# A change to a kernel

A Trainium2 kernel in raw Bass. Each change is traced through the code before it is run; then its result is given, and at the end why.

## The inputs

From the reference program:

~~~python
D_MODEL = 1024
BATCH = 1
SEQ = 1024
DEPTH = 2
GRID_W = 64
CTX_LEN = 256
HEAD_DIM = 64
A_HEADS = 6
A_KV_HEADS = 2
A_GROUP = A_HEADS // A_KV_HEADS
WINDOW = 128
B_HEADS = 4
B_QK_DIM = 32
B_V_DIM = 2 * B_QK_DIM
C_HEADS = 6
C_Q_RANK = 256
C_KV_RANK = 128
C_NOPE = 64
C_ROPE = 32
C_V = 64
MIX_WIDTH = A_HEADS * HEAD_DIM + B_HEADS * B_V_DIM + C_HEADS * C_V
D_FF = 2816
Q_BLOCK = 128
ROPE_BASE = 10000.0
NORM_EPS = 1e-6
NEG_INF = -1e30
A_SCALE = HEAD_DIM ** -0.5
B_SCALE = B_QK_DIM ** -0.5
C_SCALE = (C_NOPE + C_ROPE) ** -0.5
IN_SPLITS = (A_HEADS * HEAD_DIM, A_KV_HEADS * HEAD_DIM, A_KV_HEADS * HEAD_DIM,
             B_HEADS * 2 * B_QK_DIM, B_HEADS * 2 * B_QK_DIM, B_HEADS * B_V_DIM,
             C_Q_RANK, C_KV_RANK, C_ROPE)
D_IN = (A_HEADS * HEAD_DIM + 2 * A_KV_HEADS * HEAD_DIM + 2 * B_HEADS * 2 * B_QK_DIM
        + B_HEADS * B_V_DIM + C_Q_RANK + C_KV_RANK + C_ROPE)
kernel_name = "hybrid_dit_parallel_head_groups"
~~~

The reference program's inputs, by name, type and shape:

~~~text
x: float32 [1, 1024, 1024]
c: float32 [1, 1024]
ctx: float32 [1, 256, 1024]
c_ctx: float32 [1024]
w_ada: float32 [2, 1024, 6144]
b_ada: float32 [2, 6144]
g_pre_mix: float32 [2, 1024]
g_post_mix: float32 [2, 1024]
w_in: float32 [2, 1024, 1824]
win_sink: float32 [2, 6]
diff_lambda_q1: float32 [2, 32]
diff_lambda_k1: float32 [2, 32]
diff_lambda_q2: float32 [2, 32]
diff_lambda_k2: float32 [2, 32]
diff_sub_norm: float32 [2, 64]
mla_q_norm: float32 [2, 256]
mla_w_q_up: float32 [2, 256, 576]
mla_kv_norm: float32 [2, 128]
mla_w_kv_up: float32 [2, 128, 768]
w_out: float32 [2, 1024, 1024]
g_pre_ffn: float32 [2, 1024]
g_post_ffn: float32 [2, 1024]
w_gate: float32 [2, 1024, 2816]
w_up: float32 [2, 1024, 2816]
w_down: float32 [2, 2816, 1024]
~~~

## The kernel

This version passes the check below. Parts that the changes do not touch are left out, as marked.

~~~python
from contextlib import ExitStack
import math
import numpy as np
import concourse.bass as bass
from concourse import mybir
from concourse.alu_op_type import AluOpType as ALU
F32 = mybir.dt.float32
F32R = mybir.dt.float32r
BF16 = mybir.dt.bfloat16
ACT = mybir.ActivationFunctionType
AX_X = mybir.AxisListType.X
P = 128
BANK = 512
D = 1024
KT = D // P
SEQ, CTX = 1024, 256
TX, TC = SEQ // P, CTX // P
TT = TX + TC
TOK = SEQ + CTX
DEPTH = 2
GRID_W = 64
EPS = 1e-6
NEG = -1e30
D_IN = 1824
QR, KVR = 256, 128
QUP, KVUP = 576, 768
VW = 768
DFF = 2816
FT = DFF // P
A_SCALE, B_SCALE, C_SCALE = 64 ** -0.5, 32 ** -0.5, 96 ** -0.5
IN_AQ, IN_AV, IN_BQ, IN_BV, IN_CQ, IN_CKV, IN_KR = 0, 512, 640, 1152, 1408, 1664, 1792
IN_BANKS = (0, 512, 1024, 1408, D_IN)
PJ_CQ, PJ_CKV, PJ_KR, PJ_END = (3 * BANK + c - IN_CQ for c in (IN_CQ, IN_CKV, IN_KR, D_IN))
R_AQ, R_AK, R_BQ, R_BK, R_CQ, R_CN, R_KR, R_ALL = 0, 384, 512, 768, 1024, 1600, 1984, 2048
V_A, V_B, V_C = 0, 128, 384
def lam_init(l):
    return 0.8 - 0.6 * math.exp(-0.3 * l)
def raw(ap):
    return ap.bitcast(F32)
def heads_of(ap, heads):
    return ap.rearrange("p (h e) -> p h e", h=heads)
class Scope:
    def __init__(self, nc, ctx, tag):
        self.nc, self.ctx, self.tag = nc, ctx, tag
        self.sems = []
        ctx.callback(self.close)
    def close(self):
        if self.sems:
            self.nc.clear_and_free_semaphores(self.sems)
            self.nc.all_engine_barrier()
    def sb(self, name, shape, dt=F32):
        return self.ctx.enter_context(self.nc.sbuf_tensor(f"{self.tag}_{name}", shape, dt))
    def ps(self, name, shape, dt=F32):
        return self.ctx.enter_context(self.nc.psum_tensor(f"{self.tag}_{name}", shape, dt))
    def sem(self, name):
        self.sems.append(self.nc.alloc_semaphore(f"{self.tag}_{name}"))
        return self.sems[-1]
def three_pass(pe, out, w_hi, w_lo, m_hi, m_lo, first, last):
    pe.matmul(out, w_hi, m_hi, start=first, stop=False)
    pe.matmul(out, w_hi, m_lo, start=False, stop=False)
    return pe.matmul(out, w_lo, m_hi, start=False, stop=last)
def modulation(nc, t, dr, keep):
    NCH = 6 * D // BANK
    RING = 4
    with ExitStack() as ctx:
# ... lines 66 to 89 left out
        NVEC = 13
        @block.sync
        def _(sp):
# ... lines 93 to 104 left out
            for l in range(DEPTH):
                for j in range(2):
                    sp.dma_start(dr["gate"][l, j], gpost[:, l, j, :]).then_inc(stored, 16)
            sp.wait_ge(ones_done, 1)
            sp.dma_start(dr["ones"], raw(ones[:])).then_inc(stored, 16)
            sp.wait_ge(stored, 16 * (2 * DEPTH + 1))
        @block.gpsimd
        def _(pool):
            pool.memset(raw(ones[:]), 1.0).then_inc(ones_done, 1)
            pool.memset(keep["ident"][:], 0.0).then_inc(consts_done, 1)
            pool.memset(keep["identb"][:], 0.0).then_inc(consts_done, 1)
# ... lines 116 to 149 left out
        def _(act):
            act.wait_ge(cols_loaded, 32)
            act.activation(sT[:], cT[:], ACT.Silu).then_inc(silu_done, 1)
            act.wait_ge(lam_dots, 2 * DEPTH)
            act.activation(lame[:], lamd[:], ACT.Exp).then_inc(lam_exp, 1)
# ... lines 155 to 175 left out
        def _(dve):
# ... lines 177 to 187 left out
            for l in range(DEPTH):
                for j, part in enumerate((2, 5)):
                    dve.tensor_tensor(gpost[:, l, j, :], rows[:, l, part * D:(part + 1) * D], gpost[:, l, j, :],
                                      ALU.mult).then_inc(own, 1)
# ... lines 192 to 206 left out
def split_weights(nc, tag, pieces, ring_cols):
    RING = 4
    with ExitStack() as ctx:
# ... lines 210 to 214 left out
        def slot(i, n):
            return ring[:, i % RING, 0:n]
        @block.sync
        def _(sp):
            for i, (src, hi, lo) in enumerate(pieces):
                if i >= RING:
                    sp.wait_ge(lo_done, i - RING + 1)
                sp.dma_start(slot(i, hi.shape[-1]), src).then_inc(loaded[i % RING], 16)
        @block.scalar
        def _(act):
            for i, (src, hi, lo) in enumerate(pieces):
                act.wait_ge(loaded[i % RING], 16 * (i // RING + 1))
                act.copy(hi, slot(i, hi.shape[-1])).then_inc(hi_done, 1)
        @block.vector
        def _(dve):
            for i, (src, hi, lo) in enumerate(pieces):
                dve.wait_ge(hi_done, i + 1)
                dve.wait_ge(loaded[i % RING], 16 * (i // RING + 1))
                dve.tensor_tensor(lo, slot(i, hi.shape[-1]), raw(hi), ALU.subtract).then_inc(lo_done, 1)
def project(nc, t, dr, keep, l):
    with ExitStack() as outer:
# ... lines 236 to 243 left out
        with ExitStack() as ctx:
# ... lines 245 to 249 left out
            R = s.sb("R", [P, R_ALL])
# ... lines 251 to 265 left out
            S = {n: s.sem(n) for n in names.split()}
            block = ctx.enter_context(nc.Block())
            def src(i):
                if l == 0:
                    return t["x"][0, i * P:(i + 1) * P, :] if i < TX else t["ctx"][0, (i - TX) * P:(i - TX + 1) * P, :]
                return dr["x"][i * P:(i + 1) * P, :]
            def store(sp, i):
                store_turned(sp, i, 0)
                sp.wait_ge(S["v_hi"], 3 * (i + 1))
                sp.wait_ge(S["v_lo"], 3 * (i + 1))
                for j, v in enumerate((V_hi, V_lo)):
                    sp.dma_start(dr["V"][j, i * P:(i + 1) * P, :], raw(v[:])).then_inc(S["v_stored"], 16)
                store_turned(sp, i, 1)
            def store_turned(sp, i, half):
                sp.wait_ge(S["t_hi"], 4 * i + 2 * half + 2)
                sp.wait_ge(S["t_lo"], 4 * i + 2 * half + 2)
                for j, v in enumerate((T_hi, T_lo)):
                    sp.dma_start(dr["T"][j, half * D:(half + 1) * D, i * P:(i + 1) * P
                                         ].rearrange("(b p) n -> p b n", p=P),
                                 raw(v[:, 8 * half:8 * half + 8])).then_inc(S[f"t_stored{half}"], 16)
            @block.sync
            def _(sp):
                sp.dma_start(rot64[:], t["rot64"]).then_inc(S["rot_loaded"], 16)
                sp.dma_start(rot32[:], t["rot32"]).then_inc(S["rot_loaded"], 16)
                for i in range(3):
                    sp.dma_start(xt[:, i, :], src(i)).then_inc(x_loaded[i], 16)
                for i in range(TT):
                    if i + 3 < TT:
                        sp.wait_ge(S["h_lo"], i + 1)
                        sp.dma_start(xt[:, i % 3, :], src(i + 3)).then_inc(x_loaded[i % 3], 16)
                    store(sp, i)
                sp.wait_ge(S["t_stored0"], 32 * TT)
                sp.wait_ge(S["t_stored1"], 32 * TT)
# ... lines 299 to 302 left out
                def rsqrt(cols, i, divs):
                    nonlocal own
                    b = i % 2
                    for c, n in zip(cols, divs):
                        pool.tensor_scalar(ms[:, b, c:c + 1], ss[:, b, c:c + 1], 1.0 / n, EPS, ALU.mult, ALU.add
                                           ).then_inc(S["pool_own"], 1)
                        own += 1
                    pool.wait_ge(S["pool_own"], own)
                    lo, hi = cols[0], cols[-1] + 1
                    return pool.tensor_tensor(rs[:, b, lo:hi], ms[:, b, lo:hi],
                                              keep["mhalf"][:, 0:hi - lo], ALU.pow)
                def x_rms(i):
                    pool.wait_ge(S["x_squared"], i + 1)
                    if i >= 2:
                        pool.wait_ge(S["x_normed"], i - 1)
                    rsqrt([0], i, [D]).then_inc(S["x_rms"], 1)
# ... lines 319 to 328 left out
                def x_norm(i):
                    b = i % 2
                    act.wait_ge(x_loaded[i % 3], 16 * (i // 3 + 1))
                    if i >= 2:
                        act.wait_ge(S["x_rms"], i - 1)
                    act.activation(junk[:], xt[:, i % 3, :], ACT.Square, accum_out=ss[:, b, 0:1]
                                   ).then_inc(S["x_squared"], 1)
                    act.wait_ge(S["x_rms"], i + 1)
                    act.activation(xt[:, i % 3, :], xt[:, i % 3, :], ACT.Copy, scale=rs[:, b, 0:1]
                                   ).then_inc(S["x_normed"], 1)
                def h_split(i):
                    act.wait_ge(S["h_full"], i + 1)
                    if i >= 2:
                        act.wait_ge(S["proj_done"], 4 * (i - 1))
                    act.copy(hT_hi[:, i % 2].rearrange("p k n -> p (k n)"), xt[:, i % 3, :]).then_inc(S["h_hi"], 1)
                def r_split(i, g, bank):
                    act.wait_ge(S["r_turned"], 4 * i + g + 1)
                    if g % 2 == 0 and i >= 1:
                        act.wait_ge(S[f"t_stored{g // 2}"], 32 * i)
                    act.copy(T_hi[:, 4 * g:4 * g + 4].rearrange("p b n -> p (b n)"), bank).then_inc(S["t_hi"], 1)
# ... lines 349 to 394 left out
                def h_turn(i):
                    pe.wait_ge(S["x_normed"], i + 1)
                    if i >= 1:
                        pe.wait_ge(S["h_full"], i)
                    if i >= 2:
                        pe.wait_ge(S["kv_read_act"], i - 1)
                        pe.wait_ge(S["v_hi"], 3 * (i - 1))
                        pe.wait_ge(S["v_lo"], 3 * (i - 1))
                    for k in range(KT):
                        mm = pe.transpose(pt[:, k * P:(k + 1) * P], xt[:, i % 3, k * P:(k + 1) * P], keep["ident"][:])
                    mm.then_inc(S["h_turned"], 1)
# ... lines 406 to 419 left out
                def r_turn(i, g, bank):
                    for b in range(4):
                        c = (4 * g + b) * P
                        mm = pe.transpose(bank[:, b * P:(b + 1) * P], R[:, c:c + P], keep["ident"][:])
                    mm.then_inc(S["r_turned"], 1)
# ... lines 425 to 473 left out
            def _(dve):
                linked = 0
                def link(ins):
                    nonlocal linked
                    linked += 1
                    ins.then_inc(S["dve_own"], 1)
                    dve.wait_ge(S["dve_own"], linked)
                def h_full(i):
                    dve.wait_ge(S["h_turned"], i + 1)
                    c = 0 if i < TX else 1
                    for k in range(KT):
                        ins = dve.tensor_scalar(xt[:, i % 3, k * P:(k + 1) * P], pt[:, k * P:(k + 1) * P],
                                                keep["modT"][:, l, 1, k, c:c + 1], keep["modT"][:, l, 0, k, c:c + 1],
                                                ALU.mult, ALU.add)
                    ins.then_inc(S["h_full"], 1)
                def h_lo(i):
                    dve.wait_ge(S["h_hi"], i + 1)
                    dve.wait_ge(S["h_full"], i + 1)
                    if i >= 2:
                        dve.wait_ge(S["proj_done"], 4 * (i - 1))
                    dve.tensor_tensor(hT_lo[:, i % 2].rearrange("p k n -> p (k n)"), xt[:, i % 3, :],
                                      raw(hT_hi[:, i % 2].rearrange("p k n -> p (k n)")), ALU.subtract
                                      ).then_inc(S["h_lo"], 1)
                turn_used = None
                def place(dst, src_ap, heads, dim, tables, i, done):
                    nonlocal turn_used
                    if i >= TX:
                        dve.tensor_copy(dst, src_ap).then_inc(done, 1)
                        return
                    if turn_used is not None:
                        dve.wait_ge(*turn_used)
                    turn_used = (done, i + 1)
# ... lines 506 to 510 left out
                    for z in range(2):
                        dve.tensor_tensor(tv[:, :, :, z, :], sv[:, :, :, 1 - z, :],
                                          sin[:, :, z, :].unsqueeze(1).to_broadcast([P, heads, 2, q]), ALU.mult)
                    link(dve.tensor_tensor(dst, src_ap, cos, ALU.mult))
                    dve.tensor_tensor(dst, dst, turn[:, 0:heads * dim].rearrange("p (h e) -> p h e", h=heads),
                                      ALU.add).then_inc(done, 1)
                def values_lo(i, part, src_ap, dst, hi):
                    dve.wait_ge(S["v_hi"], 3 * i + part + 1)
                    if i >= 1 and part == 0:
                        dve.wait_ge(S["v_stored"], 32 * i)
                    dve.tensor_tensor(dst, src_ap, raw(hi), ALU.subtract).then_inc(S["v_lo"], 1)
                def r_lo(i, g, bank):
                    dve.wait_ge(S["t_hi"], 4 * i + g + 1)
                    if g % 2 == 0 and i >= 1:
                        dve.wait_ge(S[f"t_stored{g // 2}"], 32 * i)
                    dve.tensor_tensor(T_lo[:, 4 * g:4 * g + 4].rearrange("p b n -> p (b n)"), bank,
                                      raw(T_hi[:, 4 * g:4 * g + 4].rearrange("p b n -> p (b n)")), ALU.subtract
                                      ).then_inc(S["t_lo"], 1)
                def latent(i, step):
                    if step == 0:
# ... lines 531 to 539 left out
                        dve.tensor_tensor(cT_lo[:].rearrange("p k n -> p (k n)"), cn[:],
                                          raw(cT_hi[:].rearrange("p k n -> p (k n)")), ALU.subtract
                                          ).then_inc(S["c_lo"], 1)
                        r_lo(i, 0, pt[:, BANK:2 * BANK])
# ... lines 544 to 594 left out
def attention_plan(l):
    order = [("C", 0), ("A", 0), ("C", 1), ("B", 0), ("B", 1), ("C", 2), ("A", 1), ("C", 3), ("B", 2), ("B", 3),
             ("C", 4), ("B", 4), ("B", 5), ("C", 5), ("B", 6), ("B", 7)]
    units = [(kind, i, {"A": i, "B": 2 + i // 2, "C": 6 + i}[kind]) for kind, i in order]
    queries = TT if l < DEPTH - 1 else TX
    ctx_keys = list(range(TX, TT))
    steps, chunks, maxima, bounds = [], [], [], []
    for u, (kind, _, _) in enumerate(units):
        first = len(steps)
        if kind == "A":
            for q in range(queries):
                near = [] if q >= TX else [(k, m) for k, m in ((q - 1, "above"), (q, None), (q + 1, "below"))
                                           if 0 <= k < TX]
                for k, m in near + [(k, None) for k in ctx_keys]:
                    steps.append((u, len(chunks), k, m))
                chunks.append((u, q, 1, len(steps) - 1))
            rows = [(q, h) for h in range(3) for q in range(queries)]
            parts = (0,)
        else:
            for q, n in ((0, 4), (4, 4)) + (((TX, TC),) if queries > TX else ()):
                for k in (range(TT) if q < TX else ctx_keys):
                    steps.append((u, len(chunks), k, None))
                chunks.append((u, q, n, len(steps) - 1))
            rows = [(q, 0) for q in range(queries)]
            parts = (0, 1)
        tiles = []
        for j in range(0, len(rows), 2):
            tiles.append((2, rows[j:j + 2]))
            tiles += [(part, [row]) for row in rows[j:j + 2] if row[0] < TX for part in parts]
        maxima.append(tiles)
        bounds.append((first, len(steps)))
    return units, steps, chunks, maxima, bounds, queries
def attend(nc, t, dr, keep, l):
    units, steps, chunks, maxima, bounds, queries = attention_plan(l)
    G, LAG, RING, SRING = len(steps), 4, 6, 3
    NORM, SQUARE, MEAN, ROOT, FINAL, HI2, LO2, STORE = (LAG + x for x in (1, 2, 5, 6, 7, 8, 9, 10))
    HI1, LO1 = LAG + 2, LAG + 3
    TAIL = STORE + 1
    ends = {c[3]: n for n, c in enumerate(chunks)}
    starts = {b[0]: u for u, b in enumerate(bounds)}
    SCALE = {"A": A_SCALE, "B": B_SCALE, "C": C_SCALE}
    two_maps = [units[c[0]][0] == "B" for c in chunks]
    kept = [units[c[0]][0] == "B" and units[c[0]][1] % 2 == 0 for c in chunks]
    order = [sum(not k for k in kept[:n]) for n in range(len(chunks))]
    second = [n for n in range(len(chunks)) if two_maps[n] and not kept[n]]
    nth_second = {n: j for j, n in enumerate(second)}
    max_base = [sum(len(m) for m in maxima[:u]) for u in range(len(units))]
    TURN = 4
    jobs = [(-1, "tile", 0, j) for j in range(len(maxima[0]))] + [(-1, "turn", 0, 0)]
    for u in range(1, len(units)):
        a, b = bounds[u - 1][0] + 2, bounds[u - 1][1] - 10
        if units[u][0] == "B" and units[u][1] % 2 == 1:
            a, b = bounds[u - 2][1] - 10, bounds[u - 1][0] + 7
        elif units[u][0] == "B":
            b -= 2
        at = [a + j * (b - a) // len(maxima[u]) for j in range(len(maxima[u]))]
        jobs += [(g, "tile", u, j) for j, g in enumerate(at)] + [(at[-1] + TURN, "turn", u, 0)]
    jobs += [(e + MEAN, "mean", n, 0) for e, n in ends.items() if n in nth_second]
    jobs.sort(key=lambda job: job[0])
    jobs_at, bank_free = {}, []
    for x, (g, what, u, j) in enumerate(jobs):
        jobs_at.setdefault(g, []).append((what, u, j, x))
        bank_free.append({"tile": lambda: ("mx_read", max_base[u] + j + 1), "turn": lambda: ("mneg_done", u + 1),
                          "mean": lambda: ("ln_read", nth_second[u] + 1)}[what]())
    mean_bank = {job[1]: x % 3 for g in jobs_at for job in jobs_at[g] for x in job[3:] if job[0] == "mean"}
    before_slot = lambda g, lag: [n for e, n in ends.items() if e == g - lag]
    nth_a = [sum(x[0] == "A" for x in units[:u]) for u in range(len(units))]
    nth_a_chunk = [sum(units[c[0]][0] == "A" for c in chunks[:n]) for n in range(len(chunks))]
    v_load = [len({x[2] for x in units[:u + 1]}) - 1 for u in range(len(units))]
    with ExitStack() as ctx:
        s = Scope(nc, ctx, f"at{l}")
        WB = [s.sb(f"W{b}", [P, 4, TOK], F32R) for b in range(3)]
        WA = s.sb("WA", [P, 8, TOK], F32R)
        Vh = [s.sb(f"Vh{b}", [P, TT, P], F32R) for b in range(2)]
        Vl = [s.sb(f"Vl{b}", [P, TT, P], F32R) for b in range(2)]
        E = s.sb("E", [P, RING, BANK])
        H, L = s.sb("H", [P, RING, BANK], F32R), s.sb("L", [P, RING, BANK], F32R)
# ... lines 672 to 680 left out
        osq, orn = s.sb("osq", [64, 2, BANK]), s.sb("orn", [64, BANK])
        o_hi, o_lo = s.sb("o_hi", [64, 2, BANK], F32R), s.sb("o_lo", [64, 2, BANK], F32R)
        sc = s.ps("sc", [P, SRING, BANK])
        av = s.ps("av", [P, 2, BANK])
        mx = s.ps("mx", [P, 3, BANK])
        qk_loaded = [s.sem(f"qk_loaded{b}") for b in range(4)]
        v_loaded = [s.sem(f"v_loaded{b}") for b in range(2)]
        o_stored = [s.sem(f"o_stored{b}") for b in range(2)]
        names = ("s_done e_done h_done l_done av_done chunk_done o_done sink_done mx_done mx_read mcol_done mt_done "
                 "mneg_done mrow_loaded consts_done dve_own o_squared mean_done ln_read rn_done o_final o_hi_done "
                 "o_lo_done log_done rec_done")
        S = {n: s.sem(n) for n in names.split()}
        block = ctx.enter_context(nc.Block())
        NLOAD = 7
        rows_loaded = [16 * sum(3 if x[0] == "A" else 1 for x in units[:u + 1]) for u in range(len(units))]
        def rows_of(u):
            return queries * (3 if units[u][0] == "A" else 1)
        def mcol_view(u):
            return mcol[:, u % 2, 0:rows_of(u)].rearrange("p (h q) -> p h q", q=queries)
        def width(n):
            return 3 * P if units[chunks[n][0]][0] == "A" else chunks[n][2] * P
        slot = [3 if x[0] == "A" else (u - nth_a[u]) % 3 for u, x in enumerate(units)]
        W = [WA if b == 3 else WB[b] for b in slot]
        holders = [[x for x in range(u) if slot[x] == slot[u]] for u in range(len(units))]
        def use(u):
            return len(holders[u]) + 1
        @block.sync
        def _(sp):
            T, V, ones = dr["T"], dr["V"], dr["ones"]
            def load(u):
                kind, i, v = units[u]
                w, sem = W[u], qk_loaded[slot[u]]
                if holders[u]:
                    sp.wait_ge(S["s_done"], bounds[holders[u][-1]][1])
                    if kind == "A":
                        sp.wait_ge(S["sink_done"], 3 * nth_a[u])
                if kind == "A":
                    q = [T[j, R_AQ + 192 * i:R_AQ + 192 * (i + 1), :].rearrange("(h p) n -> p h n", h=3)
                         for j in range(2)]
                    k = [T[j, R_AK + 64 * i:R_AK + 64 * (i + 1), :] for j in range(2)]
                    moves = [(w[0:64, 0:3, :], q[0]), (w[64:128, 0:3, :], q[0]), (w[0:64, 6, :], k[0]),
                             (w[64:128, 6, :], k[1]), (w[0:64, 3:6, :], q[1]), (w[0:64, 7, :], k[0]),
                             (w[64:65, 7, :], ones)]
                elif kind == "B":
                    q = [T[j, R_BQ + 32 * i:R_BQ + 32 * (i + 1), :] for j in range(2)]
                    k = [T[j, R_BK + 32 * i:R_BK + 32 * (i + 1), :] for j in range(2)]
                    moves = [(w[0:32, 0, :], q[0]), (w[32:64, 0, :], q[0]), (w[64:96, 0, :], q[1]),
                             (w[0:32, 1, :], k[0]), (w[32:64, 1, :], k[1]), (w[64:96, 1, :], k[0]),
                             (w[96:97, 1, :], ones)]
                else:
                    q = [T[j, R_CQ + 96 * i:R_CQ + 96 * (i + 1), :] for j in range(2)]
                    k = [T[j, R_CN + 64 * i:R_CN + 64 * (i + 1), :] for j in range(2)]
                    kr = [T[j, R_KR:R_KR + 32, :] for j in range(2)]
                    moves = [(w[0:96, 0, :], q[0]), (w[0:96, 2, :], q[1]), (w[0:64, 1, :], k[0]),
                             (w[64:96, 1, :], kr[0]), (w[96:97, 1, :], ones), (w[0:64, 3, :], k[1]),
                             (w[64:96, 3, :], kr[1])]
                for at, (dst, src) in enumerate(moves):
                    if u == 1 and at == 4:
                        sp.wait_ge(S["mrow_loaded"], rows_loaded[0])
                    sp.dma_start(raw(dst), src).then_inc(sem, 16)
            def load_values(u):
                v = units[u][2]
                if u == 0 or v_load[u - 1] != v_load[u]:
                    if v_load[u] < 2:
                        sp.wait_ge(S["consts_done"], 7)
                    else:
                        last = max(x for x in range(u) if v_load[x] == v_load[u] - 2)
                        sp.wait_ge(S["av_done"], bounds[last][1])
                    for j, buf in enumerate((Vh, Vl)):
                        sp.dma_start(raw(buf[v_load[u] % 2][:, :, 0:64]),
                                     V[j, :, 64 * v:64 * (v + 1)].rearrange("(k p) e -> p k e", p=P)
                                     ).then_inc(v_loaded[v_load[u] % 2], 16)
            def store(n):
                u, q, tiles, _ = chunks[n]
                kind, i, _ = units[u]
                b = order[n] % 2
                sp.wait_ge(S["o_lo_done"], order[n] + 1)
                for j, buf in enumerate((o_hi, o_lo)):
                    if kind == "A":
                        dst = dr["mix"][j, 192 * i:192 * (i + 1), q * P:(q + 1) * P].rearrange("(h p) n -> p h n", h=3)
                        src = buf[:, b, 0:3 * P].rearrange("p (h n) -> p h n", h=3)
                    else:
                        row = 384 + 64 * (i // 2) if kind == "B" else 640 + 64 * i
                        dst = dr["mix"][j, row:row + 64, q * P:(q + tiles) * P]
                        src = buf[:, b, 0:tiles * P]
                    sp.dma_start(dst, raw(src)).then_inc(o_stored[b], 16)
            load(0)
            load_values(0)
            load(1)
            for g in range(G + TAIL):
                if g - LAG - 1 in starts and starts[g - LAG - 1] + 1 < len(units):
                    load_values(starts[g - LAG - 1] + 1)
                    u = starts[g - LAG - 1] + 2
                    if u < len(units) and units[u][0] != "A":
                        load(u)
                    if u + 1 < len(units) and units[u + 1][0] == "A":
                        load(u + 1)
                for n in before_slot(g, STORE):
                    if not kept[n]:
                        store(n)
            total = order[-1] + 1
            for b in range(2):
                sp.wait_ge(o_stored[b], 32 * ((total + 1 - b) // 2))
        @block.gpsimd
        def _(pool):
            for b in range(2):
                pool.memset(raw(Vh[b][:, :, 64:128]), 1.0).then_inc(S["consts_done"], 1)
                pool.memset(raw(Vl[b][:, :, 64:128]), 0.0).then_inc(S["consts_done"], 1)
            pool.wait_ge(S["consts_done"], 4)
            pool.memset(zero_one[64:65, 0:64], 0.0).then_inc(S["consts_done"], 1)
            pool.wait_ge(S["consts_done"], 5)
            pool.memset(zero_one[64:65, 64:128], 1.0).then_inc(S["consts_done"], 1)
            pool.wait_ge(S["consts_done"], 6)
            pool.memset(mean64[:], 1.0 / 64).then_inc(S["consts_done"], 1)
            def lo(n):
                b = order[n] % 2
                pool.wait_ge(S["o_hi_done"], order[n] + 1)
                if n in nth_second:
                    pool.wait_ge(S["o_final"], nth_second[n] + 1)
                else:
                    pool.wait_ge(S["o_done"], n + 1)
                if order[n] >= 2:
                    pool.wait_ge(o_stored[b], 32 * (order[n] // 2))
                pool.tensor_tensor(o_lo[:, b, 0:width(n)], o[:, n % 3, 0:width(n)], raw(o_hi[:, b, 0:width(n)]),
                                  ALU.subtract).then_inc(S["o_lo_done"], 1)
            for g in range(G + TAIL):
                for n in before_slot(g, LO1):
                    if not two_maps[n]:
                        lo(n)
                for n in before_slot(g, LO2):
                    if n in nth_second:
                        lo(n)
        @block.scalar
        def _(act):
            def negate(u, x):
                rows = rows_of(u)
                act.wait_ge(S["mt_done"], u + 1)
                if u >= 1:
                    act.wait_ge(S["mrow_loaded"], rows_loaded[u - 1])
                act.activation(mrow[0:rows, :], mx[0:rows, x % 3, 0:P], ACT.Copy, scale=-1.0
                               ).then_inc(S["mneg_done"], 1)
                act.wait_ge(S["mneg_done"], u + 1)
                if units[u][0] == "A":
                    for h in range(3):
                        act.dma_start(raw(W[u][64:65, 3 + h, 0:queries * P]),
                                      raw(mrow[h * queries:(h + 1) * queries, :])).then_inc(S["mrow_loaded"], 16)
                else:
                    act.dma_start(raw(W[u][96:97, 0, 0:queries * P]), raw(mrow[0:queries, :])
                                  ).then_inc(S["mrow_loaded"], 16)
            def hi(n):
                kind = units[chunks[n][0]][0]
                if kind == "B":
                    act.wait_ge(S["o_final"], nth_second[n] + 1)
                else:
                    act.wait_ge(S["o_done"], n + 1)
                b = order[n] % 2
                if order[n] >= 2:
                    act.wait_ge(o_stored[b], 32 * (order[n] // 2))
                act.copy(o_hi[:, b, 0:width(n)], o[:, n % 3, 0:width(n)]).then_inc(S["o_hi_done"], 1)
            def weight_sums(n):
                w = width(n)
                if units[chunks[n][0]][0] == "A":
                    act.wait_ge(S["chunk_done"], nth_a_chunk[n] + 1)
                else:
                    act.wait_ge(S["av_done"], chunks[n][3] + 1)
                if n >= 1:
                    act.wait_ge(S["rec_done"], n)
                    act.wait_ge(S["o_done"], n)
                act.activation(logs[:, 0:w], av[64:128, n % 2, 0:w], ACT.Ln).then_inc(S["log_done"], 1)
                act.wait_ge(S["log_done"], n + 1)
                act.activation(rec[:, 0:w], logs[:, 0:w], ACT.Exp, scale=-1.0).then_inc(S["rec_done"], 1)
            act.preload_act_table_set("natural_log_exp_and_others")
            negate(0, jobs_at[-1][-1][-1])
            for g in range(G + TAIL):
                for n in before_slot(g, NORM):
                    weight_sums(n)
                for n in before_slot(g, SQUARE):
                    if n in nth_second:
                        j = nth_second[n]
                        act.wait_ge(S["o_done"], n + 1)
                        if j >= 2:
                            act.wait_ge(S["mean_done"], j - 1)
                        act.activation(osq[:, j % 2, 0:width(n)], o[:, n % 3, 0:width(n)], ACT.Square
                                       ).then_inc(S["o_squared"], 1)
                    elif not kept[n]:
                        hi(n)
                for n in before_slot(g, ROOT):
                    if n in nth_second:
                        j = nth_second[n]
                        act.wait_ge(S["mean_done"], j + 1)
                        if j >= 1:
                            act.wait_ge(S["o_final"], j)
                        act.activation(orn[:, 0:width(n)], mx[0:64, mean_bank[n], 0:width(n)], ACT.Ln,
                                       bias=keep["eps"][0:64, 0:1]).then_inc(S["ln_read"], 1)
                        act.wait_ge(S["ln_read"], j + 1)
                        act.activation(orn[:, 0:width(n)], orn[:, 0:width(n)], ACT.Exp, scale=-0.5
                                       ).then_inc(S["rn_done"], 1)
                for n in before_slot(g, HI2):
                    if n in nth_second:
                        hi(n)
                if g < G:
                    u, n, _, _ = steps[g]
                    kind, i, _ = units[u]
                    if g in starts and kind == "A":
                        act.wait_ge(S["mrow_loaded"], rows_loaded[u])
                        if nth_a[u]:
                            act.wait_ge(S["chunk_done"], queries)
                        for h in range(3):
                            act.activation(esink[64:65, h, 0:queries * P], raw(W[u][64:65, 3 + h, 0:queries * P]),
                                           ACT.Exp, scale=A_SCALE, bias=keep["sink"][64:65, l, 3 * i + h:3 * i + h + 1]
                                           ).then_inc(S["sink_done"], 1)
                    w = width(n)
                    act.wait_ge(S["s_done"], g + 1)
                    if g >= RING:
                        act.wait_ge(S["l_done"], g - RING + 1)
                        act.wait_ge(S["av_done"], g - RING + 1)
                    act.activation(E[:, g % RING, 0:w], sc[:, g % SRING, 0:w], ACT.Exp, scale=SCALE[kind]
                                   ).then_inc(S["e_done"], 1)
                    act.activation(H[:, g % RING, 0:w], sc[:, g % SRING, 0:w], ACT.Exp, scale=SCALE[kind]
                                   ).then_inc(S["h_done"], 1)
                for what, u, _, x in jobs_at.get(g, ()):
                    if what == "turn":
                        negate(u, x)
        @block.tensor
        def _(pe):
            def maximum(u, j, x):
                kind, i, _ = units[u]
                w = W[u]
                part, rows = maxima[u][j]
                keys = w[:, 6, :] if kind == "A" else w[0:96, 1, :]
                def stationary(q, h):
                    cols = slice(q * P, (q + 1) * P)
                    return w[:, h, cols] if kind == "A" else w[0:96, 0, cols]
                if j == 0:
# ... lines 915 to 917 left out
                if part == 2:
                    for z, (q, h) in enumerate(rows):
                        mm = pe.matmul(bank[:, z * CTX:(z + 1) * CTX], stationary(q, h), keys[:, SEQ:TOK],
                                       start=True, stop=True)
# ... lines 922 to 935 left out
            def ring_bank(x):
                if x >= 3:
                    pe.wait_ge(S[bank_free[x - 3][0]], bank_free[x - 3][1])
            def turn_maxima(u, x):
                rows = rows_of(u)
                pe.wait_ge(S["mcol_done"], u + 1)
                ring_bank(x)
                pe.transpose(mx[0:rows, x % 3, 0:P], mcol_view(u).rearrange("p h q -> p (h q)"), keep["ident"][:]
                             ).then_inc(S["mt_done"], 1)
            def score(g):
                u, n, k, mask = steps[g]
                kind, i, _ = units[u]
                w = W[u]
                _, q, tiles, _ = chunks[n]
                if g in starts:
                    pe.wait_ge(S["mrow_loaded"], rows_loaded[u])
# ... lines 952 to 954 left out
                keys = slice(k * P, (k + 1) * P)
                cols = slice(q * P, (q + tiles) * P)
                if kind == "A":
                    o3 = out.rearrange("p (h n) -> p h n", h=3)
                    pe.matmul(o3, w[:, 6, keys], w[:, 0:3, cols], start=True, stop=False)
                    mm = pe.matmul(o3, w[0:65, 7, keys], w[0:65, 3:6, cols], start=False, stop=mask is None)
                    if mask is not None:
                        mm = pe.matmul(o3, keep["identb"][:], keep[mask][:].unsqueeze(1).to_broadcast([P, 3, P]),
                                       start=False, stop=True)
# ... lines 964 to 970 left out
            def values(g):
# ... lines 972 to 986 left out
                if last:
                    if kind == "A":
                        q = chunks[n][1]
                        pe.wait_ge(S["sink_done"], 3 * (nth_a[u] + 1))
                        pe.matmul(out.rearrange("p (h n) -> p h n", h=3), zero_one[64:65, :],
# ... lines 992 to 994 left out
            def mean(n, x):
                j = nth_second[n]
                pe.wait_ge(S["o_squared"], j + 1)
                ring_bank(x)
                pe.matmul(mx[0:64, x % 3, 0:width(n)], mean64[:], osq[:, j % 2, 0:width(n)], start=True, stop=True
                          ).then_inc(S["mean_done"], 1)
            def job(what, u, j, x):
                if what == "tile":
                    maximum(u, j, x)
                elif what == "turn":
                    turn_maxima(u, x)
                else:
                    mean(u, x)
            for each in jobs_at[-1]:
                job(*each)
            for g in range(G + MEAN + 1):
# ... lines 1011 to 1013 left out
                for each in ahead[:1]:
                    job(*each)
                if 0 <= g - LAG < G:
                    values(g - LAG)
                for each in ahead[1:]:
                    job(*each)
        @block.vector
        def _(dve):
            linked = 0
            def link(ins):
                nonlocal linked
                linked += 1
                ins.then_inc(S["dve_own"], 1)
                dve.wait_ge(S["dve_own"], linked)
            def reduce_max(u, j, x):
# ... lines 1029 to 1033 left out
                if part == 2:
                    first = h * queries + q
                    dst = mcol[:, u % 2, first:first + 2]
                    src = mx[:, x % 3, :].rearrange("p (z n) -> p z n", z=2)
                else:
                    dst = mpart[:, u % 2, part, h, q:q + 1]
                    near = (min(q + 2, TX) - max(q - 1, 0)) * P if units[u][0] == "A" else BANK
                    src = mx[:, x % 3, 0:near]
                dve.reduce_max(dst, src, AX_X).then_inc(S["mx_read"], 1)
            def maxima_done(u):
                kind, i, _ = units[u]
# ... lines 1045 to 1055 left out
            def normalise(n):
                w = width(n)
                if n >= 3 and not kept[n]:
                    done = sum(1 for x in range(n - 2) if not kept[x])
                    if done:
                        dve.wait_ge(S["o_lo_done"], done)
                dve.wait_ge(S["rec_done"], n + 1)
                if not two_maps[n]:
                    dve.tensor_tensor(o[:, n % 3, 0:w], av[0:64, n % 2, 0:w], rec[:, 0:w], ALU.mult
                                      ).then_inc(S["o_done"], 1)
                    return
                c = slice(chunks[n][1] * P, chunks[n][1] * P + w)
                if kept[n]:
                    dve.tensor_tensor(first_map[:, c], av[0:64, n % 2, 0:w], rec[:, 0:w], ALU.mult
                                      ).then_inc(S["o_done"], 1)
# ... lines 1071 to 1075 left out
            def row_maxima(g):
                for what, u, j, x in jobs_at.get(g, ()):
                    if what == "tile":
                        reduce_max(u, j, x)
                        if j == len(maxima[u]) - 1:
                            maxima_done(u)
            row_maxima(-1)
            for g in range(G + TAIL):
                for n in before_slot(g, NORM):
                    normalise(n)
                for n in before_slot(g, FINAL):
                    if n in nth_second:
                        dve.wait_ge(S["rn_done"], nth_second[n] + 1)
                        w = width(n)
                        dve.scalar_tensor_tensor(out=o[:, n % 3, 0:w], in0=o[:, n % 3, 0:w],
# ... lines 1091 to 1093 left out
                if g < G:
                    w = width(steps[g][1])
                    dve.wait_ge(S["h_done"], g + 1)
                    if g >= RING:
                        dve.wait_ge(S["av_done"], g - RING + 1)
                    dve.tensor_tensor(L[:, g % RING, 0:w], E[:, g % RING, 0:w], raw(H[:, g % RING, 0:w]), ALU.subtract
                                      ).then_inc(S["l_done"], 1)
def mix_out(nc, t, dr, keep, l, h_hi, h_lo):
    NT = TT if l < DEPTH - 1 else TX
    with ExitStack() as outer:
# ... lines 1104 to 1107 left out
        with ExitStack() as ctx:
            s = Scope(nc, ctx, f"mo{l}")
            mix = s.sb("mix", [P, 2, 2, KT, P], F32R)
            x = s.sb("x", [P, 2, D])
            y = s.sb("y", [P, 2, D])
# ... lines 1113 to 1121 left out
            S = {n: s.sem(n) for n in names.split()}
            block = ctx.enter_context(nc.Block())
            @block.sync
            def _(sp):
                for c in range(2):
                    sp.dma_start(gate[:, c, :], dr["gate"][l, 0, c].partition_broadcast(P)).then_inc(S["gate_loaded"], 16)
                def store(i):
                    sp.wait_ge(S["x_done"], i + 1)
                    sp.dma_start(dr["x1"][i * P:(i + 1) * P, :], x[:, i % 2, :]).then_inc(x_stored[i % 2], 16)
                for i in range(NT):
                    b = i % 2
                    if i >= 2:
                        store(i - 2)
                        sp.wait_ge(S["mm_done"], i - 1)
                        sp.wait_ge(x_stored[b], 16 * (i // 2))
                        sp.wait_ge(S["normed"], i - 1)
                    for j in range(2):
                        sp.dma_start(raw(mix[:, b, j]), dr["mix"][j, :, i * P:(i + 1) * P].rearrange("(k p) n -> p k n", p=P)
                                     ).then_inc(loaded[b], 16)
                    if l == 0:
                        src = t["x"][0, i * P:(i + 1) * P, :] if i < TX else t["ctx"][0, (i - TX) * P:(i - TX + 1) * P, :]
                    else:
                        src = dr["x"][i * P:(i + 1) * P, :]
                    sp.dma_start(x[:, b, :], src).then_inc(loaded[b], 16)
                for i in (NT - 2, NT - 1):
                    store(i)
                for b in range(2):
                    sp.wait_ge(x_stored[b], 16 * ((NT + 1 - b) // 2))
# ... lines 1150 to 1188 left out
            def _(pe):
                def turn(i):
                    pe.wait_ge(S["normed"], i + 1)
                    if i >= 1:
                        pe.wait_ge(S["full"], i)
                    for k in range(KT):
                        mm = pe.transpose(pt[:, k * P:(k + 1) * P], y[:, i % 2, k * P:(k + 1) * P], keep["ident"][:])
                    mm.then_inc(S["turned"], 1)
                for i in range(NT):
# ... lines 1198 to 1202 left out
                    for n in range(2):
                        for k in range(KT):
                            c = slice(n * BANK, (n + 1) * BANK)
                            mm = three_pass(pe, pm[:, b, c], mix[:, b, 0, k, :], mix[:, b, 1, k, :],
                                            wo_hi[:, k, c], wo_lo[:, k, c], k == 0, k == KT - 1)
                    mm.then_inc(S["mm_done"], 1)
# ... lines 1209 to 1212 left out
            def _(dve):
                dve.wait_ge(S["gate_loaded"], 32)
                for i in range(NT + 1):
# ... lines 1216 to 1226 left out
                    if i >= 1:
# ... lines 1228 to 1238 left out
                        dve.tensor_tensor(h_lo[:, :, sl], y[:, j % 2, :].rearrange("p (k n) -> p k n", k=KT),
                                          raw(h_hi[:, :, sl]), ALU.subtract).then_inc(S["lo"], 1)
def ffn(nc, t, dr, keep, l, h_hi, h_lo, acc):
    NT = TT if l < DEPTH - 1 else TX
    CH = [(a, min(a + BANK, NT * P)) for a in range(0, NT * P, BANK)]
    NC = len(CH)
    PAIRS = FT // 2
    with ExitStack() as ctx:
        s = Scope(nc, ctx, f"ff{l}")
        rawp = [s.sb(f"raw{b}", [P, D]) for b in range(3)]
        w_hi = s.sb("w_hi", [P, 2, 2, D], F32R)
        w_lo = s.sb("w_lo", [P, 2, 2, D], F32R)
# ... lines 1251 to 1257 left out
        S = {n: s.sem(n) for n in names.split()}
        CREDIT, D_CREDIT = 2, 1
        block = ctx.enter_context(nc.Block())
        def gate_up(name, f):
            return t[name][l].rearrange("(k p) (f n) -> f p k n", p=P, n=P)[f]
        def down(f):
            return t["w_down"][l].rearrange("(f p) n -> f p n", p=P)[f]
        def count(i, p):
            return 6 * i + p + 4
        @block.sync
        def _(sp):
            def load(q, slot, src, wait):
                if wait is not None:
                    sp.wait_ge(S["w_lo_done"], wait)
                dst = rawp[slot][:]
                if len(src.shape) == 3:
                    dst = dst.rearrange("p (k n) -> p k n", k=KT)
                sp.dma_start(dst, src).then_inc(raw_loaded[slot], 16)
            def turn(i, last):
                for p in range(2 if last else 6):
                    src = down(2 * i + p) if p < 2 else gate_up(("w_gate", "w_up")[p % 2], 2 * (i + 1) + (p - 2) // 2)
                    load(None, (4 + p) % 3, src, 6 * i + p + 2)
            for p in range(4):
                load(None, p % 3, gate_up(("w_gate", "w_up")[p % 2], p // 2), p - 2 if p >= 3 else None)
# ... lines 1282 to 1285 left out
        def _(pool):
            for j in range(NT):
                ins = pool.memset(acc[:, j, :], 0.0)
            ins.then_inc(S["zeroed"], 1)
        def split(eng, p, i, hi_side):
# ... lines 1291 to 1306 left out
            else:
                eng.wait_ge(S["w_hi_done"], done)
                eng.wait_ge(raw_loaded[slot], 16 * uses)
                eng.tensor_tensor(lo, rawp[slot][:], raw(hi), ALU.subtract).then_inc(S["w_lo_done"], 1)
        @block.scalar
        def _(act):
            def turn(i, last):
                for f in range(2):
                    for c, (a, b) in enumerate(CH):
                        e = 2 * NC * i + f * NC + c
                        z = (f * NC + c) % 2
# ... lines 1318 to 1392 left out
def ffn_out(nc, t, dr, keep, l, acc, out):
    NT = TT if l < DEPTH - 1 else TX
    with ExitStack() as ctx:
# ... lines 1396 to 1402 left out
        S = {n: s.sem(n) for n in ("gate_loaded", "squared", "rms", "pool_own", "gated", "x_done")}
        block = ctx.enter_context(nc.Block())
        @block.sync
        def _(sp):
            for c in range(2):
                sp.dma_start(gate[:, c, :], dr["gate"][l, 1, c].partition_broadcast(P)).then_inc(S["gate_loaded"], 16)
            def store(i):
                sp.wait_ge(S["x_done"], i + 1)
                dst = out[0, i * P:(i + 1) * P, :] if l == DEPTH - 1 else dr["x"][i * P:(i + 1) * P, :]
                sp.dma_start(dst, x[:, i % 3, :]).then_inc(stored[i % 3], 16)
            for i in range(NT):
                b = i % 3
                if i >= 3:
                    store(i - 3)
                    sp.wait_ge(stored[b], 16 * (i // 3))
                sp.dma_start(x[:, b, :], dr["x1"][i * P:(i + 1) * P, :]).then_inc(loaded[b], 16)
            for i in range(NT - 3, NT):
                store(i)
# ... lines 1421 to 1423 left out
        def _(act):
            for i in range(NT):
                if i >= 2:
                    act.wait_ge(S["squared"], i - 1)
                act.activation(junk[:, i % 2, :], acc[:, i, :], ACT.Square, accum_out=ss[:, i:i + 1]).then_inc(S["squared"], 1)
        @block.gpsimd
        def _(pool):
            for i in range(NT):
                pool.wait_ge(S["squared"], i + 1)
                pool.tensor_scalar(ms[:, i:i + 1], ss[:, i:i + 1], 1.0 / D, EPS, ALU.mult, ALU.add
                                   ).then_inc(S["pool_own"], 1)
                pool.wait_ge(S["pool_own"], i + 1)
                pool.tensor_tensor(rs[:, i:i + 1], ms[:, i:i + 1], keep["mhalf"][:, 0:1], ALU.pow
                                   ).then_inc(S["rms"], 1)
        @block.vector
        def _(dve):
            dve.wait_ge(S["gate_loaded"], 32)
            for i in range(NT):
                dve.wait_ge(S["rms"], i + 1)
                dve.wait_ge(S["squared"], i + 1)
                dve.scalar_tensor_tensor(out=acc[:, i, :], in0=acc[:, i, :], scalar=rs[:, i:i + 1],
                                         in1=gate[:, 0 if i < TX else 1, :], op0=ALU.mult, op1=ALU.mult
                                         ).then_inc(S["gated"], 1)
                dve.wait_ge(S["gated"], i + 1)
                dve.wait_ge(loaded[i % 3], 16 * (i // 3 + 1))
                dve.tensor_tensor(x[:, i % 3, :], x[:, i % 3, :], acc[:, i, :], ALU.add).then_inc(S["x_done"], 1)
def trunk(nc, t, out):
    dr = {
        "T": nc.dram_tensor("rows_T", (2, R_ALL, TOK), F32, kind="Internal").ap(),
        "V": nc.dram_tensor("values", (2, TOK, VW), F32, kind="Internal").ap(),
        "mix": nc.dram_tensor("mix_T", (2, D, TOK), F32, kind="Internal").ap(),
        "x": nc.dram_tensor("residual", (TOK, D), F32, kind="Internal").ap(),
        "x1": nc.dram_tensor("residual_mid", (TOK, D), F32, kind="Internal").ap(),
        "gate": nc.dram_tensor("gates", (DEPTH, 2, 2, D), F32, kind="Internal").ap(),
        "ones": nc.dram_tensor("ones_row", (1, TOK), F32, kind="Internal").ap(),
    }
    with ExitStack() as ctx:
# ... lines 1461 to 1471 left out
        for l in range(DEPTH):
            project(nc, t, dr, keep, l)
            attend(nc, t, dr, keep, l)
            NT = TT if l < DEPTH - 1 else TX
# ... lines 1476 to 1482 left out
_INS = ["x", "c", "ctx", "c_ctx", "w_ada", "b_ada", "g_pre_mix", "g_post_mix", "w_in", "win_sink",
# ... lines 1484 to 1486 left out
def rotary_table(dim):
    half = dim // 2
    pos = np.arange(SEQ)
    freqs = (np.float32(10000.0) ** (-np.arange(0, half, 2, dtype=np.float32) / np.float32(half))).astype(np.float32)
    table = np.zeros((2, SEQ, dim), np.float32)
    for a, p in enumerate((pos // GRID_W, pos % GRID_W)):
        ang = p.astype(np.float32)[:, None] * freqs[None, :]
        cos, sin = np.cos(ang), np.sin(ang)
        o = a * half
        table[0, :, o:o + half] = np.concatenate([cos, cos], 1)
        table[1, :, o:o + half] = np.concatenate([-sin, sin], 1)
    return np.ascontiguousarray(table.reshape(2, TX, P, dim).transpose(2, 0, 1, 3))
def kernel(**inputs):
# ... lines 1500 to 1505 left out
    for name, a in given.items():
        arrays[f"in_{name}"] = a
        t[name] = nc.dram_tensor(f"in_{name}", a.shape, mybir.dt.from_np(a.dtype), kind="ExternalInput").ap()
    out = nc.dram_tensor("out_x", (1, SEQ, D), F32, kind="ExternalOutput").ap()
# ... lines 1510 to 1513 left out
~~~

## The check

Each version is built for the chip and then run in the instruction-level simulator with its race detector on. The run must end, and the outputs must be finite and agree with the reference within bounds. A version can fail by a data race, a semaphore race, a deadlock, NaN or inf, wrong values, a read of memory that it has not written, or a refusal by the build. The simulator fills memory that was never written with NaN and refuses most reads of bytes that still belong to an earlier tile.

## Change 1, to the kernel above

~~~diff
--- before.py
+++ after.py
@@ -750,20 +750,6 @@
                         sp.dma_start(raw(buf[v_load[u] % 2][:, :, 0:64]),
                                      V[j, :, 64 * v:64 * (v + 1)].rearrange("(k p) e -> p k e", p=P)
                                      ).then_inc(v_loaded[v_load[u] % 2], 16)
-            def store(n):
-                u, q, tiles, _ = chunks[n]
-                kind, i, _ = units[u]
-                b = order[n] % 2
-                sp.wait_ge(S["o_lo_done"], order[n] + 1)
-                for j, buf in enumerate((o_hi, o_lo)):
-                    if kind == "A":
-                        dst = dr["mix"][j, 192 * i:192 * (i + 1), q * P:(q + 1) * P].rearrange("(h p) n -> p h n", h=3)
-                        src = buf[:, b, 0:3 * P].rearrange("p (h n) -> p h n", h=3)
-                    else:
-                        row = 384 + 64 * (i // 2) if kind == "B" else 640 + 64 * i
-                        dst = dr["mix"][j, row:row + 64, q * P:(q + tiles) * P]
-                        src = buf[:, b, 0:tiles * P]
-                    sp.dma_start(dst, raw(src)).then_inc(o_stored[b], 16)
             load(0)
             load_values(0)
             load(1)
@@ -775,9 +761,6 @@
                         load(u)
                     if u + 1 < len(units) and units[u + 1][0] == "A":
                         load(u + 1)
-                for n in before_slot(g, STORE):
-                    if not kept[n]:
-                        store(n)
             total = order[-1] + 1
             for b in range(2):
                 sp.wait_ge(o_stored[b], 32 * ((total + 1 - b) // 2))
@@ -849,6 +832,20 @@
                 act.activation(logs[:, 0:w], av[64:128, n % 2, 0:w], ACT.Ln).then_inc(S["log_done"], 1)
                 act.wait_ge(S["log_done"], n + 1)
                 act.activation(rec[:, 0:w], logs[:, 0:w], ACT.Exp, scale=-1.0).then_inc(S["rec_done"], 1)
+            def store(n):
+                u, q, tiles, _ = chunks[n]
+                kind, i, _ = units[u]
+                b = order[n] % 2
+                act.wait_ge(S["o_lo_done"], order[n] + 1)
+                for j, buf in enumerate((o_hi, o_lo)):
+                    if kind == "A":
+                        dst = dr["mix"][j, 192 * i:192 * (i + 1), q * P:(q + 1) * P].rearrange("(h p) n -> p h n", h=3)
+                        src = buf[:, b, 0:3 * P].rearrange("p (h n) -> p h n", h=3)
+                    else:
+                        row = 384 + 64 * (i // 2) if kind == "B" else 640 + 64 * i
+                        dst = dr["mix"][j, row:row + 64, q * P:(q + tiles) * P]
+                        src = buf[:, b, 0:tiles * P]
+                    act.dma_start(dst, raw(src)).then_inc(o_stored[b], 16)
             act.preload_act_table_set("natural_log_exp_and_others")
             negate(0, jobs_at[-1][-1][-1])
             for g in range(G + TAIL):
@@ -875,6 +872,9 @@
                         act.wait_ge(S["ln_read"], j + 1)
                         act.activation(orn[:, 0:width(n)], orn[:, 0:width(n)], ACT.Exp, scale=-0.5
                                        ).then_inc(S["rn_done"], 1)
+                for n in before_slot(g, STORE):
+                    if not kept[n]:
+                        store(n)
                 for n in before_slot(g, HI2):
                     if n in nth_second:
                         hi(n)
~~~

### Trace

1. The diff, hunk by hunk.
 - Hunk 1 removes `store(n)` from the sync block of `attend`. It waited on `o_lo_done`, read `o_hi`/`o_lo` slot `order[n] % 2`, wrote `dr["mix"]` and incremented `o_stored[b]` twice by 16.
 - Hunk 2 removes its call in SP's slot loop, at `before_slot(g, STORE)`. SP's closing waits on `o_stored` stay.
 - Hunk 3 adds the same `store(n)` to the scalar block, with `act.wait_ge` and `act.dma_start`.
 - Hunk 4 calls it in ACT's slot loop, after the ROOT work and before HI2.
 - Shapes, slots, PSUM banks and semaphore names do not change.

2. Legality of the new DMAs. Source is SBUF, destination is DRAM, and both are fp32 through `raw(src)`, so there is no cast. The Trainium skill's DMA page counts ACT as a HWDGE issuer, and `negate` already issues DMAs there. This closes.

3. Does `store` on ACT read finished bytes? It waits `act.wait_ge(S["o_lo_done"], order[n] + 1)`. Pool's `lo(n)` first waits `o_hi_done >= order[n] + 1`, so that increment follows both the `o_hi` and the `o_lo` write. For order 0 the wait is for 1, and both slot 0 buffers are then complete. The line closes the read side.

4. Count of `o_stored`. Each store adds 2 x 16 = 32 to slot `order % 2`, as before. `hi(n)` and `lo(n)` wait for `32 * (order[n] // 2)`, which is every earlier store of that slot. SP's final waits use the same total, so the values agree. What changes is who issues the increments: ACT waits on `o_stored` in `hi` and is now the only engine that raises it. Does every store come before the `hi` that needs it in ACT's program?

5. Slot offsets: LAG = 4, SQUARE = 6, HI2 = 12, STORE = 14. For kinds A and C, `hi(n)` runs at `end(n) + 6`. For a second B map it runs at `end(n) + 12`. The store of order m runs at `end(m) + 14`. For an A or C chunk with order k, ACT needs `end(k-2) + 14 <= end(k) + 6`. At equality SQUARE precedes STORE within the trip, so the ends must lie more than 8 slots apart.

6. First chunks of layer 0, where `queries = TT = 10`. Unit 0 is ("C", 0):
 - chunk 0: q 0..3, 10 keys, steps 0..9, end 9, order 0;
 - chunk 1: q 4..7, 10 keys, steps 10..19, end 19, order 1;
 - chunk 2: q 8..9, the 2 context keys, steps 20..21, end 21, order 2.
 Unit 1 is ("A", 0). Its q = 0 takes k = 0, 1 and two context keys, so chunk 3 has steps 22..25, end 25, order 3. None of these is kept.

7. ACT's trips by hand:
 - g = 15: `hi(0)`, no `o_stored` wait.
 - g = 23: `store(0)`. Pool's `lo(0)` at slot 16 needs `o_hi_done >= 1`, given at g = 15, and `o_done`. The store can issue, and `o_stored[0]` goes to 32.
 - g = 25: `hi(1)`, no wait on `o_stored`.
 - g = 27: `hi(2)` waits `o_stored[0] >= 32`, met by the store issued at g = 23.
 - g = 31: `hi(3)` has b = 1 and executes `act.wait_ge(o_stored[b], 32 * (order[n] // 2))`, that is `o_stored[1] >= 32`.
 - g = 33: `store(1)` would be issued, 19 + 14.
 At g = 31 `o_stored[1]` is 0, because order 1 is the first store on that slot and stands two trips later in the same stream.

8. Can anything else raise `o_stored[1]`? The only increments are in `store`, and the SP copy is gone. ACT is held at its own wait in program order, so it never reaches the DMA at g = 33. Before the change SP could reach slot 33 while ACT waited, since `store(1)` there needed only `o_lo_done >= 2`, with `lo(1)` at slot 26. That independence is what hunks 1 and 2 remove.

9. The stall spreads. ACT issues no `E`/`H` exponentials for g = 31 on, so DVE stops at `h_done` and PE lacks the later `h_done` progress. Pool's `lo(3)` waits `o_hi_done >= 4`, and SP's closing wait on `o_stored` is unmet.

10. Remaining places. A middle A chunk has 5 steps, so ends two apart differ by 10 and store precedes `hi` (14 < 16). The context chunks break again: with q = 7 ending at e, q = 8 ends at e + 2, its `hi` is at e + 8, and the store of q = 6 is at e + 10. SP's loads lose no wait of their own, as only the store's `o_lo_done` wait left with it. The unprinted parts of `values`, `score` and `maximum` cannot alter the ACT order shown.

11. Forecast: no race or illegal operand appears ahead of the stall. ACT should wait for ever in layer 0 at slot 31 for an increment that its own slot 33 would issue, on every schedule. A deadlock is expected.

Verdict before the run: it deadlocks (chance of passing: 2 in 100).

### Result

The version deadlocked.

~~~text
DeadlockException: Deadlock detected!
simulate(): machine quiescent with 28 timeline(s) still parked — deadlock:
  core 0 I-11360: parked on SemWait { wait: SyncWait { sync_type: semaphore, id: 111, ant_name: Some("at0_h_done"), wait_mode: sem_ge_imm, wait_value: Some(32), wait_reg: None }, receive_overhead_ns: 11 }
  core 0 I-3658: parked on SemWait { wait: SyncWait { sync_type: semaphore, id: 113, ant_name: Some("at0_av_done"), wait_mode: sem_ge_imm, wait_value: Some(64), wait_reg: None }, receive_overhead_ns: 0 }
  core 0 I-3807: parked on SemWait { wait: SyncWait { sync_type: semaphore, id: 130, ant_name: Some("at0_o_hi_done"), wait_mode: sem_ge_imm, wait_value: Some(4), wait_reg: None }, receive_overhead_ns: 8 }
  core 0 I-4188: parked on SemWait { wait: SyncWait { sync_type: semaphore, id: 108, ant_name: Some("at0_o_stored1"), wait_mode: sem_ge_imm, wait_value: Some(32), wait_reg: None }, receive_overhead_ns: 8 }
  core 0 I-7293: parked on SemWait { wait: SyncWait { sync_type: semaphore, id: 111, ant_name: Some("at0_h_done"), wait_mode: sem_ge_imm, wait_value: Some(32), wait_reg: None }, receive_overhead_ns: 29 }
[cut]
~~~

## Trying a fix

Step 7 found it: ACT is parked on `at0_o_stored1` >= 32 in `hi(3)`, before its own `store(1)`. Step 9 explains Pool's `o_hi_done` >= 4. The added `STORE` loop is at fault; A and C stores must sit at `LO1 + 1`, which also mends step 10's context chunks.

~~~diff
--- before.py
+++ after.py
@@ -873,6 +873,9 @@
                         act.activation(orn[:, 0:width(n)], orn[:, 0:width(n)], ACT.Exp, scale=-0.5
                                        ).then_inc(S["rn_done"], 1)
+                for n in before_slot(g, LO1 + 1):
+                    if not two_maps[n]:
+                        store(n)
                 for n in before_slot(g, STORE):
-                    if not kept[n]:
+                    if n in nth_second:
                         store(n)
                 for n in before_slot(g, HI2):
~~~

A and C stores move to end + 8. Their `hi` at end + 6 then needs ends of orders two apart to differ by more than 2; the smallest gap is 4, between A's q = 7 and q = 9. B stores stay at 14, one slot after `lo`. The new risk is ACT waiting sooner on `o_lo_done`, but Pool's `lo` needs only earlier ACT and DVE slots. Left-out waits remain a small doubt. Chance of passing: 90 in 100.

The patched version passed the check.

The pass confirms that ACT can issue each store ahead of the `hi` that awaits it; the patched version was not run on a chip. This cures the fault and keeps the stores on ACT. The try's "must sit at `LO1 + 1`" is too strict: with a smallest gap of 4, a store at end + 9 would also precede the `hi` that waits for it. It gives up slack: an A or C store now stands one slot after Pool's `lo` instead of seven, so ACT may stand at `o_lo_done` sooner. The unchanged B placement was not tested alone. The printed lines show no other place to mend.

## Why change 1 failed

The deciding rule comes from the code: an in-order stream cannot meet its own wait with a later instruction. In the first kernel SP issued the stores, independently of ACT's wait in `hi`, so the late `STORE` slot did no harm. A chip would hang too.

The trace in hindsight. Step 7 decided it, with the bound of step 5, and both hold. Step 9's "SP's closing wait on `o_stored` is unmet" is not where SP stands: SP is likely parked earlier, in `load_values` for unit 3, on `av_done` >= 64, since unit 1 ends at 22 + 42 = 64. The second break in step 10 (`hi` at e + 8, store at e + 10) recounts correctly but was not run, as the first stall came before it. The patched version does not have it: that store comes at e + 4.

To carry over. When a DMA store moves onto an engine whose own stream waits for that store's completion to reuse a buffer, compare program positions for every reuse of a buffer, first where the two uses lie closest together: each store must be issued before the wait that needs it.
